# A change to a kernel

A Trainium2 kernel in Tile. Each change is traced through the code before it is run; then its result is given, and at the end why.

## The inputs

From the reference program:

~~~python
D_MODEL = 1024
BATCH = 1
SEQ = 128
DEPTH = 2
DEC_BATCH = 1
DEC_SEQ = 512
PAST_LEN = 128
GRID_W = 64
DH = 64
NA_HEADS = 8
NA_WIN_ROWS = 8
NA_WIN_COLS = 16
GQA_HEADS = 8
GQA_KV = 2
SWA_HEADS = 8
SWA_KV = 2
SWA_WINDOW = 128
ML_HEADS = 4
ML_DH = 128
ML_CHUNK = 64
Q_BLOCK = 128
N_BRANCH = 4
BRANCH_W = NA_HEADS * DH
D_FF = ((8 * D_MODEL // 3 + 255) // 256) * 256
ROPE_BASE = 10000.0
NORM_EPS = 1e-6
IN_SIZES = (NA_HEADS * DH, NA_HEADS * DH, NA_HEADS * DH,
            GQA_HEADS * DH, GQA_KV * DH, GQA_KV * DH,
            SWA_HEADS * DH, SWA_KV * DH, SWA_KV * DH,
            ML_HEADS * ML_DH, ML_HEADS * ML_DH, ML_HEADS * ML_DH, ML_HEADS * ML_DH, 2 * ML_HEADS, 2 * ML_HEADS,
            N_BRANCH * D_MODEL)
N_IN = sum(IN_SIZES)
ML_F_OFFSET = sum(IN_SIZES[:14])
kernel_name = 'hybrid_flow_trunk_step'
~~~

The reference program's inputs, by name, type and shape:

~~~text
x_prompt: float32 [1, 128, 1024]
x_sample: float32 [1, 512, 1024]
cache_na_kv: float32 [1, 2, 2, 128, 8, 64]
cache_gqa_kv: float32 [1, 2, 2, 128, 2, 64]
cache_swa_kv: float32 [1, 2, 2, 128, 2, 64]
state_mlstm_C: float32 [1, 2, 2, 4, 128, 128]
state_mlstm_n: float32 [1, 2, 2, 4, 128]
state_mlstm_m: float32 [1, 2, 2, 4]
c: float32 [1, 1024]
c_ctx: float32 [1024]
w_mod: float32 [2, 1024, 6144]
b_mod: float32 [2, 6144]
norm1_g: float32 [2, 1024]
norm2_g: float32 [2, 1024]
w_in: float32 [2, 1024, 9232]
b_in: float32 [2, 9232]
na_rpb: float32 [2, 8, 15, 31]
gqa_q_g: float32 [2, 64]
gqa_k_g: float32 [2, 64]
swa_sink: float32 [2, 8]
mlstm_norm_g: float32 [2, 512]
w_branch: float32 [2, 4, 512, 1024]
w_out: float32 [2, 1024, 1024]
w_ffn_in: float32 [2, 1024, 5632]
w_ffn_out: float32 [2, 2816, 1024]
final_norm_g: float32 [1024]
~~~

## The kernel

This version passes the check below. Parts that the changes do not touch are left out, as marked.

~~~python
from contextlib import ExitStack
import numpy as np
import concourse.bass as bass
import concourse.tile as tile
from concourse import mybir
from concourse.masks import make_identity
from concourse._compat import with_exitstack
from concourse.tile_scheduler import get_on_chip_tiles_written_by_instruction
F32 = mybir.dt.float32
F32R = mybir.dt.float32r
AF = mybir.ActivationFunctionType
ALU = mybir.AluOpType
AX = mybir.AxisListType
P = 128
D = 1024
KT = 8
NS = 512
NP = 128
NTOK = 640
NTT = 5
DFF = 2816
NFF = 22
GRID = 64
EPS = 1e-6
BIG = 1e30
QS = 0.125
MS = float(np.float32(128 ** -0.5))
EARLY, LATE = ((0, 256),), ((256, 384),)
GROUPS = EARLY + LATE
ORDER = (2, 3, 4, 0, 1)
O_AQ, O_AK, O_AV = 0, 512, 1024
O_BQ, O_BK, O_BV = 1536, 2048, 2176
O_CQ, O_CK, O_CV = 2304, 2816, 2944
O_MQ, O_MK, O_MV, O_MO = 3072, 3584, 4096, 4608
O_MI, O_MF, O_G = 5120, 5128, 5136
FM = {}
FM_COLS = []
def _fm(name, start):
    FM[name] = len(FM_COLS)
    FM_COLS.append(np.arange(start, start + 128))
for _p in range(4):
    _fm(("Aq", _p), O_AQ + 128 * _p)
    _fm(("Ak", _p), O_AK + 128 * _p)
    _fm(("Av", _p), O_AV + 128 * _p)
for _p in range(4):
    _fm(("Bq", _p), O_BQ + 128 * _p)
_fm("Ck", O_CK)
_fm("Cv", O_CV)
for _p in range(4):
    _fm(("Cq", _p), O_CQ + 128 * _p)
for _p in range(4):
    _fm(("Dq", _p), O_MQ + 128 * _p)
    _fm(("Dk", _p), O_MK + 128 * _p)
for _i in range(4):
    for _j in range(8):
        _fm(("G", _i, _j), O_G + 1024 * _i + 128 * _j)
NFM = len(FM_COLS)
TM0_COLS = np.arange(O_BK, O_BK + 256)
TMD_COLS = [np.concatenate([np.arange(O_MV + 128 * h, O_MV + 128 * h + 128),
                            np.arange(O_MO + 128 * h, O_MO + 128 * h + 128)]
                           + ([np.arange(O_MI, O_MI + 16)] if h == 0 else [])) for h in range(4)]
S_N1, S_N2, S_GQ, S_GK, S_MG, S_SINK, S_BM = NFM, NFM + 8, NFM + 16, NFM + 17, NFM + 18, NFM + 22, NFM + 30
NSM = NFM + 62
FF_SPLIT = (6, 6, 5, 5)
WPRI = 20000
NPRI = 2000
BGRATES = (1.5, 0.5)
RATES = (1.0, 0.7, 1.1, 1.1)
def _block_plan():
    plan, off = {}, 0
    def add(key, x):
        nonlocal off
        plan[key] = (off, x)
        off += P * x
    for j in range(NFM):
        add(("fm", j), 1024)
    for hf in range(2):
        add(("tm0", hf), 1024)
    for h in range(4):
        for hf in range(2):
            add(("tmd", h, hf), 4 * len(TMD_COLS[h]))
    for i in range(4):
        for jj in range(4):
            add(("br", i, jj), 1024)
    for n in range(4):
        for hf in range(2):
            add(("wo", n, hf), 1024)
    for j in range(2 * NFF):
        add(("fi", j), 1024)
    k0 = 0
    for g, cnt in enumerate(FF_SPLIT):
        for n in range(4):
            k = 0
            while k < cnt:
                c = min(4, cnt - k)
                add(("fo", g, n, k), c * 256)
                k += c
        k0 += cnt
    return plan, off
PLAN, WLEN = _block_plan()
def pack_weights(w_in, w_branch, w_out, w_ffn_in, w_ffn_out):
    L = w_in.shape[0]
    flat = np.empty((L, WLEN), np.float32)
    def put(l, key, a):
        off, x = PLAN[key]
        flat[l, off:off + P * x] = a.reshape(P * x)
    def kmajor(a):
        kt = a.shape[0] // P
        return np.ascontiguousarray(a.reshape(kt, P, a.shape[1]).transpose(1, 0, 2))
    for l in range(L):
        for j, cols in enumerate(FM_COLS):
            put(l, ("fm", j), kmajor(w_in[l][:, cols[0]:cols[-1] + 1]))
        t0 = w_in[l][:, TM0_COLS]
# ... lines 114 to 130 left out
        k0 = 0
        for g, cnt in enumerate(FF_SPLIT):
            for n in range(4):
                k = 0
# ... lines 135 to 141 left out
def natten_layout(rpb):
    L = rpb.shape[0]
# ... lines 144 to 146 left out
    kinds = ((0, ("E", 0)), (1, (0, 1)), (3, ("E", 2)))
    for kind, (blk, tl) in enumerate(kinds):
        for ti, t in enumerate(tl):
            cols = tiles[t]
            for q in range(P):
# ... lines 152 to 183 left out
def trunk(ctx: ExitStack, tc: tile.TileContext, a: dict, depth: int):
    nc = tc.nc
    V, S, G, T, SY = nc.vector, nc.scalar, nc.gpsimd, nc.tensor, nc.sync
    def pool(name, bufs, **k):
        return ctx.enter_context(tc.tile_pool(name=name, bufs=bufs, **k))
# ... lines 189 to 191 left out
    def ring(name, n, shape, dt=F32, pl=cp):
        tiles = [pl.tile(shape, dt, name=f"{name}{i}") for i in range(n)]
        at = [-1]
        def take():
            at[0] += 1
            return tiles[at[0] % n]
        return take
    class Slots:
        follow = {}
        def __init__(self, name, n, width):
            self.name, self.width = name, width
            self.pools = [pool(f"{name}{i}", 1) for i in range(n)]
            self.free = list(range(n))
            self.where, self.last, self.count = {}, {}, 0
        def take(self, dt=F32):
            assert self.free, f"no {self.name} buffer is free"
            i = self.free.pop(0)
            self.count += 1
            t = self.pools[i].tile([P, self.width], dt, tag=f"{self.name}{i}", name=f"{self.name}{i}_{self.count}")
            self.where[t.name] = i
            if i in self.last:
                Slots.follow[t.name] = self.last[i]
            self.last[i] = t.name
            return t
        def give(self, *ts):
            for t in ts:
                assert self.where[t.name] not in self.free
                self.free.append(self.where[t.name])
    Slots.follow = {}
    def after(ins, prev, why):
        tc.add_manual_dep(ins, prev.name, mybir.DependencyInfo(mybir.DependencyClass.NoSync, mybir.DependencyReason.DATA),
                          reason=why)
    def queue():
        last = [None]
        def start(dst, src):
            SY.dma_start(dst, src)
            ins = list(nc.cur_bb.bb.instructions)[-1]
            if last[0] is not None:
                after(ins, last[0], "loads in the order of the trace")
            last[0] = ins
        return start
    def in_trace_order():
        first = {}
        for ins in list(nc.cur_bb.bb.instructions):
            for t in get_on_chip_tiles_written_by_instruction(ins):
                first.setdefault(t.name, ins)
                if t.name in Slots.follow:
                    after(ins, first[Slots.follow[t.name]], "buffers in the order of the trace")
    def arena(name, counts):
        at = {n: 0 for n in counts}
        tiles = {n: cp.tile([P, n * cnt], F32, name=f"{name}{n}") for n, cnt in counts.items()}
        def take(n, parts=P):
            x = n * (at[n] % counts[n])
            at[n] += 1
            return tiles[n][0:parts, x:x + n]
        return take
# ... lines 248 to 255 left out
    t512 = ring("t", 2, [P, 512])
    ta512 = ring("ta", 1, [P, 512])
    f640 = ring("f", 3, [P, NTOK])
    p640 = ring("P", 4, [P, NTOK])
# ... lines 260 to 266 left out
    def r32(t, n=1280):
        return t[:, :n]
    ident = cp.tile([P, P], F32, name="ident")
    make_identity(nc, ident)
    sel = cp.tile([P, 4], F32, name="sel")
    V.memset(sel, 0.0)
    V.memset(sel[:, 0:4:3], 1.0)
    mhalf = cp.tile([P, 10], F32, name="mhalf")
    V.memset(mhalf, -0.5)
    cmask = cp.tile([P, 768], F32, name="cmask")
    tri = (cmask[:, P:2 * P], cmask[:, 4 * P:5 * P])
    tab = cp.tile([P, 2 * NS], F32, name="tab")
    sm = cp.tile([P, NSM], F32, name="sm")
    nsink = cp.tile([P, 8], F32, name="nsink")
    zif = cp.tile([P, NTT, 16], F32, name="zif")
    cols = cp.tile([P, NTT, 8, 4], F32, name="mcols")
    decb = cp.tile([P, 2, 4, NTT], F32, name="decb")
    modc = cp.tile([P, 2, 2, KT], F32, name="modc")
    modr = cp.tile([P, 2, 2, KT, 2], F32, name="modr")
    bone = cp.tile([P, 2], F32, name="bone")
    csil = cp.tile([P, KT, 2], F32, name="csil")
# ... lines 288 to 290 left out
    hT = cp.tile([P, KT, 2, NTOK], F32R, name="hT")
    bg = [0.0, 0.0, []]
    def bg_steps(n):
        while n > 0 and bg[2]:
            if next(bg[2][0], None) is None:
                bg[2].pop(0)
            else:
                n -= 1
    def tick():
        bg[1] += bg[0]
        bg_steps(int(bg[1]))
        bg[1] -= int(bg[1])
    def wload(l, key, piece=512, load=SY.dma_start):
        off, x = PLAN[key]
        with tc.high_priority(offset=WPRI):
            raw = raw_ring()
            load(raw[:, :x], a["wflat"][l, off:off + P * x].rearrange("(p x) -> p x", p=P))
            out = []
            for s0 in range(0, x, piece):
# ... lines 310 to 313 left out
                out.append((hi, lo))
        return out
    def run(gen):
        for _ in gen:
            tick()
    def mm3(ps, kn, lhs, rhs):
        for k in range(kn):
            T.matmul(ps, lhs(k, 0), rhs(k, 0), start=(k == 0), stop=False)
            T.matmul(ps, lhs(k, 0), rhs(k, 1), start=False, stop=False)
            T.matmul(ps, lhs(k, 1), rhs(k, 0), start=False, stop=(k == kn - 1))
            if k % 4 == 3 and k < kn - 1:
                yield
    def fm(pieces, kn, mov, cb, groups=GROUPS):
        for (c0, n) in groups:
            ps = acc()
            yield from mm3(ps[:, :n], kn,
                           lambda k, w: pieces[k // 4][w][:, (k % 4) * P:(k % 4 + 1) * P],
                           lambda k, w: mov(k, w, c0, n))
            cb(ps, c0, n)
            yield
    def hmov(k, w, c0, n):
        return hT[:, k, w, c0:c0 + n]
    def fm_in(l, name, cb):
        yield from fm(wload(l, ("fm", FM[name])), KT, hmov, cb)
    def tm(pieces, per, kn, n, lhs, cb, tts=range(NTT)):
        for tt in tts:
            ps = acc()
            yield from mm3(ps[:, :n], kn, lambda k, w: lhs(k, w, tt),
                           lambda k, w: pieces[k // per][w][:, (k % per) * n:(k % per + 1) * n])
            cb(ps, tt)
            yield
    def hlhs(k, w, tt):
        return hT[:, k, w, tt * P:(tt + 1) * P]
    def split(hi, lo, src):
        i = S.copy(hi, src)
        V.tensor_tensor(lo, src, hi.bitcast(F32), ALU.subtract)
        return i
    def rsqrt(dst, ss, n, scale, take=smallb):
        t = take(n)
        V.tensor_scalar(t, ss, scale, EPS, ALU.mult, ALU.add)
        G.tensor_tensor(dst, t, mhalf[:, :n], ALU.pow)
    gt_d = [dp.tile([2, 2, D], F32, name=f"gt_d{l}") for l in range(depth)]
    def mod_slice(ch):
        w, s = ch // 6, (ch // 2) % 3
        return modr[:, w, s, 4 * (ch % 2):4 * (ch % 2) + 4, :]
    def adaln_acc(accs, w, kk, first=False):
        for v in range(2):
            s = csil[:, kk, v:v + 1]
            if first or kk == 0:
                V.tensor_scalar(accs[v][:, :512], w, s, None, ALU.mult)
            else:
                V.scalar_tensor_tensor(accs[v][:, :512], w, s, accs[v][:, :512], ALU.mult, ALU.add)
    def adaln_cols(dst, accs):
        for v in range(2):
            ps = (bT if v else bS)()
            for j in range(4):
                T.transpose(ps[:, j * P:(j + 1) * P], accs[v][:, P * j:P * j + P], ident)
            V.tensor_reduce(dst(v), ps.rearrange("p (j n) -> p j n", j=4), AX.X, ALU.add)
    def adaln_chunk(l, ch):
        gate = (ch // 2) % 3 == 2
        accs = [ofs.take() for _ in range(2)]
        slots = [(qs, qs.take()), (ofs, ofs.take()), (ofs, ofs.take())]
        bufs = [slots[0][1][:, 0:512], slots[1][1][:, :512], slots[0][1][:, 512:1024], slots[2][1][:, :512]]
        def load(k):
            if k < KT:
                SY.dma_start(bufs[k % 4], a["w_mod"][l, P * k:P * k + P, 512 * ch:512 * ch + 512])
            elif gate and k == KT:
                for v in range(2):
                    SY.dma_start(bufs[0][4 * v:4 * v + 4, :P],
                                 a["b_mod"][l, 512 * ch:512 * ch + 512].rearrange("(j n) -> j n", n=P))
        for k in range(3):
            load(k)
        yield True
        for k in range(KT):
            adaln_acc(accs, bufs[k % 4], k)
            load(k + 3)
            yield True
        if gate:
            col = smallb(10)[:, :8]
            adaln_cols(lambda v: col[:, 4 * v:4 * v + 4], accs)
            yield True
            ps = acc()
            T.transpose(ps[:8, :P], col, ident)
            V.tensor_tensor(bufs[1][0:8, :P], ps[:8, :P], bufs[0][0:8, :P], ALU.add)
            for v in range(2):
                SY.dma_start(gt_d[l][ch // 6, v, 512 * (ch % 2):512 * (ch % 2) + 512].rearrange("(j n) -> j n", n=P),
                             bufs[1][4 * v:4 * v + 4, :P])
        else:
            adaln_cols(lambda v: mod_slice(ch)[:, :, v], accs)
        have.add((l, ch))
        ofs.give(*accs)
        for pl, t in slots:
            pl.give(t)
        yield True
    def smalls(l):
        SY.dma_start(sm, a["smalls"][l])
    def start():
        big = bigs.take()
        xs = [big[:, tt * D:(tt + 1) * D] for tt in range(NTT)]
        xT = [ms.take() for _ in range(4)]
        held = [(pl, pl.take()) for pl, n in ((ks, 6), (qs, 3)) for _ in range(n)]
        bufs = [(x()[:, :512], y()[:, :512]) for x, y in ((f640, f640), (f640, ta512), (p640, p640), (p640, p640))]
        bufs += [(t[:, 0:512], t[:, 512:1024]) for t in [t for _, t in held] + xs]
        order = (0, 2, 1, 3)
        q = queue()
        def load(at):
            src = a["w_mod"][0, 256 * (at % 4):256 * (at % 4) + 256, 512 * order[at // 4]:512 * order[at // 4] + 512]
            with tc.high_priority(offset=4 * WPRI):
                for k in range(2):
                    q(bufs[at][k], src[P * k:P * k + P])
        def x_load(tt):
            with tc.high_priority(offset=4 * WPRI):
                q(xs[tt], a["x_sample"][tt * P:(tt + 1) * P, :] if tt < 4 else a["x_prompt"])
        def x_norm(tt):
            x = xs[tt]
            r = norm_r(norm_sum(x, 512, D, norm_sum(x, 0, 512)))
            V.tensor_scalar(x, x, r, None, ALU.mult)
            for hf in range(2):
                ps = (bT if hf else bS)()
                for k in range(4):
                    T.transpose(ps[:, k * P:(k + 1) * P], x[:, (4 * hf + k) * P:(4 * hf + k + 1) * P], ident)
                for k in range(2):
                    S.copy(xT[2 * hf + k].rearrange("p (k n) -> p k n", k=2)[:, :, tt * P:(tt + 1) * P],
                           ps[:, 2 * k * P:2 * (k + 1) * P].rearrange("p (k n) -> p k n", k=2))
        for tt in range(NTT):
            x_load(tt)
        for at in range(8):
            load(at)
        with tc.high_priority(offset=3 * WPRI):
            q(sm, a["smalls"][0])
            first = [wload(0, ("fm", FM[("Aq", 0)]), load=q)]
        for at in range(8, 12):
            load(at)
        with tc.high_priority(offset=3 * WPRI):
            first.append(wload(0, ("fm", FM[("Ak", 0)]), load=q))
        load(12)
        for tt in range(NTT):
            x_norm(tt)
            if tt < 3:
                load(13 + tt)
        for x, ch in enumerate(order):
            accs = [ofs.take() for _ in range(2)]
            ps = acc()
            nv = 4 if x < 3 else 2
            for k in range(KT):
                w = bufs[4 * x + k // 2][k % 2]
                if k < nv:
                    adaln_acc(accs, w, k)
                else:
                    T.matmul(ps[:2], csil[:, k, :], w, start=(k == nv), stop=False)
            for v in range(2):
                T.matmul(ps[:2], sel[:, 2 * v:2 * v + 2], accs[v][:, :512], start=False, stop=(v == 1))
            V.tensor_copy(accs[0][:2, :512], ps[:2])
            pc = acc()
            for j in range(4):
                T.transpose(pc[:, 2 * j:2 * j + 2], accs[0][:2, P * j:P * j + P], ident[:2, :2])
            V.tensor_copy(mod_slice(ch), pc[:, 0:8].rearrange("p (j v) -> p j v", j=4))
            ofs.give(*accs)
            if x % 2 == 0:
                continue
            k0 = 2 * x - 2
            mod_cols(0, slice(k0, k0 + 4))
            for k in range(k0, k0 + 4):
                z = xT[k // 2][:, NTOK * (k % 2):NTOK * (k % 2) + NTOK]
                h = f640()
                for v, c0, c1 in ((0, 0, NS), (1, NS, NTOK)):
                    S.activation(h[:, c0:c1], z[:, c0:c1], AF.Identity, bias=modc[:, 1, v, k:k + 1],
                                 scale=modc[:, 0, v, k:k + 1])
                V.tensor_copy(hT[:, k, 0, :], h)
                V.tensor_tensor(hT[:, k, 1, :], h, hT[:, k, 0, :].bitcast(F32), ALU.subtract)
# ... lines 484 to 486 left out
        ms.give(*xT)
        return first
    def mod_cols(w, kt=slice(0, KT)):
        at = S_N2 if w else S_N1
        b0 = S_BM + 16 * w
        for v in range(2):
            V.tensor_tensor(modc[:, 1, v, kt], modr[:, w, 0, kt, v], sm[:, b0:b0 + 8][:, kt], ALU.add)
            V.tensor_tensor(modc[:, 0, v, kt], modr[:, w, 1, kt, v], sm[:, b0 + 8:b0 + 16][:, kt], ALU.add)
            V.scalar_tensor_tensor(modc[:, 0, v, kt], modc[:, 0, v, kt], 1.0, sm[:, at:at + 8][:, kt], ALU.add, ALU.mult)
    def norm_sum(x, c0, c1, ss=None):
        junk = t512()
        s1 = ssq(1)
        S.activation(junk[:, :c1 - c0], x[:, c0:c1], AF.Square, accum_out=s1)
        if ss is None:
            V.tensor_scalar(s1, s1, 1.0 / D, EPS, ALU.mult, ALU.add)
        else:
            V.scalar_tensor_tensor(s1, s1, 1.0 / D, ss, ALU.mult, ALU.add)
        return s1
    def norm_r(ss):
        r = smallb(1)
        G.tensor_tensor(r, ss, mhalf[:, 0:1], ALU.pow)
        return r
    def norm_front(x, ss, pl):
        xq = pl.take()
        V.tensor_scalar(xq[:, :D], x, norm_r(ss), None, ALU.mult)
        return xq
    def norm_back(xq, tt, pl, buf=f640):
        v = 1 if tt == 4 else 0
        for hf in range(2):
# ... lines 516 to 519 left out
            for k in range(4):
                kt = 4 * hf + k
                out, z, sc, sh = h[:, k * P:(k + 1) * P], ps[:, k * P:(k + 1) * P], modc[:, 0, v, kt:kt + 1], modc[:, 1, v, kt:kt + 1]
                if k < 3:
                    S.activation(out, z, AF.Identity, bias=sh, scale=sc)
                else:
                    V.tensor_scalar(out, z, sc, sh, ALU.mult, ALU.add)
# ... lines 527 to 532 left out
    def norm_tm(xs, n, pieces, per, kn, lhs, gt, st, pl, w):
        fronts = []
        res = residual(xs, gt, n)
        if n == 3 and w is not None:
            mod_cols(w)
        def cb(ps, tt):
            with tc.high_priority(offset=NPRI):
                done_tile(ps, tt)
        def done_tile(ps, tt):
            res(ps, tt)
            if n:
                st[tt] = norm_sum(xs[tt], 256 * n if n > 1 else 0, 256 * n + 256, st.get(tt))
            if n == 3:
                if w is None:
                    final(xs[tt], st[tt], tt)
                    return
                if fronts:
                    norm_back(*fronts.pop())
                fronts.append((norm_front(xs[tt], st[tt], pl), tt, pl))
        run(tm(pieces, per, kn, 256, lhs, cb, ORDER))
        return lambda: norm_back(*fronts.pop(), t512) if fronts else None
    x_d = dp.tile([NTT, P, D], F32, name="x_d")
    def x_load(l):
        big = bigs.take()
        xs = [big[:, tt * D:(tt + 1) * D] for tt in range(NTT)]
        for tt in range(NTT):
            if l == 0:
                SY.dma_start(xs[tt], a["x_sample"][tt * P:(tt + 1) * P, :] if tt < 4 else a["x_prompt"])
            else:
                SY.dma_start(xs[tt], x_d[tt])
        return big, xs
    def put_q(qt, r):
        for h in range(2):
            a0, b0 = 64 * h, 64 - 64 * h
            S.copy(qt[a0:a0 + 64, h, :], r[a0:a0 + 64, :])
            V.tensor_tensor(qt[b0:b0 + 64, h, :], r[a0:a0 + 64, :], qt[a0:a0 + 64, h, :].bitcast(F32), ALU.subtract)
    def put_k(src, half, kh, kl, dup_lo):
        o = 64 - half
        S.copy(kh[half:half + 64], src)
        S.copy(kh[o:o + 64], src)
        V.tensor_tensor(kl[half:half + 64], src, kh[half:half + 64].bitcast(F32), ALU.subtract)
        if dup_lo:
            V.tensor_tensor(kl[o:o + 64], src, kh[half:half + 64].bitcast(F32), ALU.subtract)
    def pt_evac(ps, n):
        hi, lo = pth_ring(), ptl_ring()
        S.copy(hi[:, :n], ps[:, :n])
        V.tensor_tensor(lo[:, :n], ps[:, :n], hi[:, :n].bitcast(F32), ALU.subtract)
        return hi, lo
    def o_evac(po, n, pieces):
        t = ta512()
        S.copy(t[:64, :n], po[64:128, :n])
        for out, view in pieces:
            V.tensor_tensor(out, view(po[0:64, :n]), view(t[:64, :n]), ALU.add)
    def o_done(d, i):
        d["big"] = bigs.take(F32R)
        oT = d["oT"] = d["big"].rearrange("p (k w n) -> p k w n", k=4, w=2)
        for kt in range(4):
            of = d["of"].pop((i, kt))
            split(oT[:, kt, 0, :], oT[:, kt, 1, :], of)
            ofs.give(of)
    def pipeline(units):
        rest = None
        for unit in units:
# ... lines 596 to 598 left out
            steps, after = unit
            for x, step in enumerate(steps):
                step()
                if x == 0 and rest:
                    rest()
                yield
# ... lines 605 to 607 left out
    def prompt_unit(qt, kph, kpl, vp, kind, scal, ofull):
        st = {}
        def qk():
            ps = bS()
            for h in range(2):
                q = qt[:, h, NS:NTOK]
                T.matmul(ps[:, h * P:(h + 1) * P], q, kph(h), start=True, stop=False)
                T.matmul(ps[:, h * P:(h + 1) * P], q, kpl(h), start=False, stop=True)
            pv = ps[:, :256].rearrange("p (h k) -> p h k", h=2)
            m = small(2)
# ... lines 618 to 629 left out
            for h in range(2):
                S.activation(pb[:, h * P:(h + 1) * P], ps[:, h * P:(h + 1) * P], AF.Exp,
                             bias=m[:, h:h + 1], scale=sc[h], accum_out=l[:, h:h + 1])
            if kind == "C":
                e = small(2)
# ... lines 635 to 640 left out
        def tr():
            pt = bT()
            for h in range(2):
                T.transpose(pt[:, h * P:(h + 1) * P], st["pb"][:, h * P:(h + 1) * P], ident)
            st["hl"] = pt_evac(pt, 256)
        def pv():
            hi, lo = st["hl"]
            po = bO()
            for h in range(2):
                T.matmul(po[:, h * P:(h + 1) * P], vp(h), hi[:, h * P:(h + 1) * P], start=True, stop=False)
                T.matmul(po[:, h * P:(h + 1) * P], vp(h), lo[:, h * P:(h + 1) * P], start=False, stop=True)
            o_evac(po, 256, [(ofull[64 * h:64 * h + 64, NS:NTOK], lambda z, h=h: z[:, h * P:(h + 1) * P])
                             for h in range(2)])
        return qk, tr, pv
    def a_proj(l, p, d, big=None, hook=None, first=None):
        held = (ks.take(F32R), ks.take(F32R), ms.take(F32R), ms.take(F32R), qs.take(F32R))
        vt = r32(held[0]).rearrange("p (t h x) -> p t h x", t=5, h=2)
# ... lines 658 to 662 left out
        d[("A", p)] = (vt, kpr, vpr, kts, qt, held)
        def perm_evac(f, bias, scale, keys):
            fk = f[:, :NS].rearrange("p (t r c) -> p t r c", t=4, c=16)
            fe = f[:, :P].rearrange("p (r g c) -> p r g c", g=2, c=8)
            def cb(ps, c0, n):
# ... lines 668 to 670 left out
                if keys:
                    for rr in range(rows):
                        S.activation(fk[:, 1:4, r0 + rr, :], src[:, rr, 8:56].rearrange("p (t c) -> p t c", c=16),
                                     AF.Identity, bias=bias, scale=scale)
                    s8 = ps[:, :256].rearrange("p (r e c) -> p r e c", r=rows, c=8)
                    S.activation(fe[:, r0:r0 + rows], s8[:, :, ::7, :], AF.Identity, bias=bias, scale=scale)
                else:
                    S.activation(fk[:, :, r0:r0 + rows, :].rearrange("p t r c -> p r t c"),
                                 src.rearrange("p r (t c) -> p r t c", c=16), AF.Identity, bias=bias, scale=scale)
                if n > 256:
                    S.activation(f[:, NS:NTOK], ps[:, 256:384], AF.Identity, bias=bias, scale=scale)
            return cb
        cvt = f640()
        SY.dma_start(cvt[:, :P], a["ck_na"][l, 128 * p:128 * p + 128, :])
        SY.dma_start(cvt[:, P:2 * P], a["cv_na"][l, :, 128 * p:128 * p + 128])
        for h in range(2):
            put_k(cvt[64 * h:64 * h + 64, :P], 64 * h, kts[h][:, 0, :P], kts[h][:, 1, :P], False)
        split(vt[:, 0, :, 0:64], vt[:, 0, :, 64:128], cvt[:, P:2 * P].rearrange("p (h x) -> p h x", h=2))
        bq = smallb(1)
# ... lines 690 to 692 left out
        f = f640()
        wq, wk = first or [wload(l, ("fm", FM[(x, p)])) for x in ("Aq", "Ak")]
        for groups in (LATE, EARLY) if big is not None else (GROUPS,):
            yield from fm(wq, KT, hmov, perm_evac(fq, bq, QS, False), groups)
            if hook:
                hook()
                hook = None
            if big is None:
                put_q(qt, fq)
            yield from fm(wk, KT, hmov, perm_evac(f, sm[:, FM[("Ak", p)]:FM[("Ak", p)] + 1], 1.0, True), groups)
        if big is not None:
            put_q(qt, fq)
            bigs.give(big)
        for h in range(2):
            put_k(f[64 * h:64 * h + 64, :NS], 64 * h, kts[h][:, 0, P:], kts[h][:, 1, P:], False)
            put_k(f[64 * h:64 * h + 64, NS:], 64 * h, kpr[:, h, 0], kpr[:, h, 1], True)
        pc = acc()
# ... lines 710 to 726 left out
        split(vpr[:, :, 0:64], vpr[:, :, 64:128], ko)
        if first:
            SY.dma_start(tab, a["rope"])
            SY.dma_start(cmask, a["cmask"])
            SY.dma_start(bone, a["bone"])
    def a_attn(l, d):
# ... lines 733 to 735 left out
        def head(p, h):
# ... lines 737 to 739 left out
            def qk(blocks):
# ... lines 741 to 747 left out
                for b in blocks:
                    q = qt[:, h, b * P:(b + 1) * P]
                    ps = bS()
                    for (k0, k1, d0) in segs[b]:
                        T.matmul(ps[:, d0:d0 + k1 - k0], q, kts[h][:, 0, k0:k1], start=True, stop=False)
                        T.matmul(ps[:, d0:d0 + k1 - k0], q[s0:s0 + 64], kts[h][s0:s0 + 64, 1, k0:k1], start=False,
                                 stop=True)
                    pb = p640()
                    m = small(1)
                    l_ = small(1)
                    V.tensor_tensor_reduce(out=pb[:, :384], in0=ps[:, :384], in1=bias[:, (0, 1, 1, 2)[b], :], scale=1.0,
                                           scalar=-3e38, op0=ALU.add, op1=ALU.max, accum_out=m)
                    V.tensor_scalar(m, m, -1.0, None, ALU.mult)
# ... lines 761 to 766 left out
            def tr(i):
                pt = bT()
                for x, (b, c) in enumerate(batches[i]):
                    T.transpose(pt[:, x * P:(x + 1) * P], st["P"][b][:, c * P:(c + 1) * P], ident)
                st["hl"].append(pt_evac(pt, 512))
            def pv(i):
# ... lines 773 to 776 left out
                for w in range(2):
                    if i == 0:
                        T.matmul(po, vt[:, 0, h, :], hl[w], start=(w == 0), stop=False)
                    elif i == 1:
                        T.matmul(po[:, :256], vt[:, 2, h, :], hl[w][:, :256], start=False, stop=False)
                        T.matmul(po[:, 256:], vt[:, 4, h, :], hl[w][:, 256:], start=False, stop=False)
                    else:
                        T.matmul(po[:, 128:384], vt[:, 3, h, :], hl[w][:, :256], start=False, stop=False)
                        T.matmul(po.rearrange("p (b n) -> p b n", b=4)[:, ::3, :], vt[:, 1, h, :],
                                 hl[w][:, 256:].rearrange("p (b n) -> p b n", b=2), start=False, stop=(w == 1))
            def end():
                pv(2)
                o_evac(st["po"], 512, [(d["of"][(0, p)][s0:s0 + 64, :NS].rearrange("p (r b c) -> p b r c", b=4, c=16)[:, b],
                                        lambda z, b=b: z[:, b * P:(b + 1) * P].rearrange("p (r c) -> p r c", c=16))
                                       for b in range(4)])
            def two():
                tr(1)
                pv(0)
            def three():
                tr(2)
                pv(1)
# ... lines 798 to 806 left out
                def end(pv=fns[2], held=held, p=p):
                    pv()
                    ks.give(*held[0:2])
                    ms.give(*held[2:4])
                    qs.give(held[4])
                    done.add(f"A-attn{p}")
                yield fns[:2], end
        yield from pipeline(units())
    def rope(f):
        t1 = t512()
        V.stream_shuffle(t1[:, :NS], f[:, :NS], [(i + 16) % 32 for i in range(32)])
        V.tensor_tensor(t1[:, :NS], t1[:, :NS], tab[:, NS:2 * NS], ALU.mult)
        V.tensor_tensor(f[:, :NS], f[:, :NS], tab[:, :NS], ALU.mult)
        V.tensor_tensor(f[:, :NS], t1[:, :NS], f[:, :NS], ALU.add)
    def kv_slots():
        held = [ks.take(F32R) for _ in range(4)]
        kh, kl = [r32(t).rearrange("p (g n) -> p g n", g=2) for t in held[:2]]
        vt = r32(held[2]).rearrange("p (t g x) -> p t g x", t=5, g=2)
        pr = r32(held[3], 768)
        return dict(kh=kh, kl=kl, vt=vt, kpr=pr[:, :512].rearrange("p (w g n) -> p w g n", w=2, g=2),
                    vpr=pr[:, 512:768].rearrange("p (g x) -> p g x", g=2), held=held)
    def ctx_kv(l, st, name, at):
        cvt = f640()
        SY.dma_start(cvt[:, :P], a["ck_" + name][l])
        SY.dma_start(cvt[:, P:2 * P], a["cv_" + name][l])
        for g in range(2):
            put_k(cvt[64 * g:64 * g + 64, :P], 64 * g, st["kh"][:, g, at:at + P],
                  st["kl"][:, g, at:at + P], True)
        split(st["vt"][:, 0, :, 0:64], st["vt"][:, 0, :, 64:128], cvt[:, P:2 * P].rearrange("p (g x) -> p g x", g=2))
    def k_out(st, f, pieces):
        for g in range(2):
            src = f[64 * g:64 * g + 64]
            for (c0, n, at) in pieces:
                put_k(src[:, c0:c0 + n], 64 * g, st["kh"][:, g, at:at + n], st["kl"][:, g, at:at + n], True)
            put_k(src[:, NS:], 64 * g, st["kpr"][:, 0, g], st["kpr"][:, 1, g], True)
    def b_proj(l, d):
# ... lines 843 to 873 left out
        def turn(tt):
            pt = acc()
            T.transpose(pt[:, :P], zs[tt][:, :P], ident)
            S.activation(f[:, tt * P:(tt + 1) * P], pt[:, :P], AF.Identity, scale=sm[:, S_GK:S_GK + 1])
        yield from tm(pieces, 2, KT, 256, hlhs, cb)
        yield
# ... lines 880 to 912 left out
    def gq_proj(l, br, p, d):
# ... lines 914 to 918 left out
        if br == "B":
# ... lines 920 to 924 left out
            def cb(ps, c0, n):
                S.activation(sq[:, c0:c0 + n], ps[:, :n], AF.Square, bias=sm[:, jb:jb + 1])
                S.activation(f[:, c0:c0 + n], ps[:, :n], AF.Identity, bias=bq, scale=gs)
            yield from fm_in(l, ("Bq", p), cb)
            pn = acc()
# ... lines 930 to 933 left out
        else:
            bq = smallb(1)
            V.tensor_scalar(bq, sm[:, jb:jb + 1], -QS, None, ALU.mult)
            yield from fm_in(l, ("Cq", p), lambda ps, c0, n: S.activation(f[:, c0:c0 + n], ps[:, :n], AF.Identity, bias=bq, scale=-QS))
        rope(f)
        put_q(qt, f)
        d[(br, p)] = (qt, rs, qslot)
    def gq_attn(l, br, d):
# ... lines 942 to 946 left out
        def block(p, b, po):
# ... lines 948 to 955 left out
            def qk(h):
                if h == 0 and b == 0:
                    d["of"][(i, p)] = ofs.take()
                q = qt[:, h, b * P:(b + 1) * P]
                pb = p640()
                if br == "B":
                    mm = small(2)
                    r = rs[:, 2 * b + h:2 * b + h + 1]
                    for x, (k0, k1) in enumerate(((0, 320), (320, 640))):
                        ps = bS()
                        T.matmul(ps[:, :k1 - k0], q, st["kh"][:, g, k0:k1], start=True, stop=False)
                        T.matmul(ps[:, :k1 - k0], q, st["kl"][:, g, k0:k1], start=False, stop=True)
                        V.tensor_tensor_reduce(out=pb[:, k0:k1], in0=ps[:, :k1 - k0], in1=r.broadcast_to([P, k1 - k0]),
                                               scale=1.0, scalar=(-3e38 if x == 0 else mm[:, 0:1]), op0=ALU.mult,
                                               op1=ALU.max, accum_out=mm[:, x:x + 1])
                    V.tensor_scalar(m[:, h:h + 1], mm[:, 1:2], -1.0, None, ALU.mult)
                    S.activation(pb, pb, AF.Exp, bias=m[:, h:h + 1], accum_out=l_[:, h:h + 1])
                else:
                    ps = bS()
                    T.matmul(ps[:, :nk], q, st["kh"][:, g, c0:c0 + nk], start=True, stop=False)
                    T.matmul(ps[:, :nk], q, st["kl"][:, g, c0:c0 + nk], start=False, stop=True)
                    hh = 2 * p + h
                    V.tensor_tensor_reduce(out=pb[:, :nk], in0=ps[:, :nk], in1=cmask[:, mo:mo + nk], scale=1.0,
                                           scalar=nsink[:, hh:hh + 1], op0=ALU.add, op1=ALU.min,
                                           accum_out=m[:, h:h + 1])
                    S.activation(pb[:, :nk], pb[:, :nk], AF.Exp, bias=m[:, h:h + 1], scale=-1.0,
                                 accum_out=l_[:, h:h + 1])
                u["P"].append(pb)
# ... lines 984 to 991 left out
                        V.tensor_scalar(u["P"][h][:, :nk], u["P"][h][:, :nk], l_[:, h:h + 1], None, ALU.mult)
            def tr(x):
                tl = tiles[2 * x:2 * x + 2]
                pt = bT()
                for y in range(len(tl)):
                    for h in range(2):
                        T.transpose(pt[:, (2 * y + h) * P:(2 * y + h + 1) * P],
                                    u["P"][h][:, (2 * x + y) * P:(2 * x + y + 1) * P], ident)
                u["hl"].append(pt_evac(pt, 256 * len(tl)))
            def pv(x):
                if x == 0 and b % 2 == 0:
                    po[0] = bO()
                out = po[0][:, 256 * (b % 2):256 * (b % 2) + 256]
                for y, t in enumerate(tiles[2 * x:2 * x + 2]):
                    for w in range(2):
                        T.matmul(out, st["vt"][:, t, g, :], u["hl"][x][w][:, 256 * y:256 * y + 256],
                                 start=(x == 0 and y == 0 and w == 0), stop=(2 * x + y == len(tiles) - 1 and w == 1))
                if x == nb - 1 and b % 2 == 1:
                    of = d["of"][(i, p)]
                    o_evac(po[0], 512, [(of[64 * h:64 * h + 64, 128 * (b - 1):128 * (b + 1)].rearrange("p (b n) -> p b n", b=2),
# ... lines 1012 to 1028 left out
                def end(pv=fns[2], qslot=qslot, p=p):
                    pv()
                    qs.give(qslot)
                    done.add(f"{br}-attn{p}")
# ... lines 1033 to 1058 left out
    mdr = [dp.tile([8, NTOK], F32, name=f"mdr{l}") for l in range(depth)]
    ddr = [dp.tile([8, NTT], F32, name=f"ddr{l}") for l in range(depth)]
    def d_rows(l, d):
# ... lines 1062 to 1073 left out
        S.activation(e, e, AF.Ln, bias=1.0)
# ... lines 1075 to 1090 left out
        for dr in range(2):
# ... lines 1092 to 1096 left out
            def rng(c):
                if dr == 0:
                    return slice(c * P, (c + 1) * P)
                lo = c * P
                return slice(lo + P - 1, lo - 1 if lo else None, -1)
            def last(c):
                x = c * P + (P - 1 if dr == 0 else 0)
                return slice(x, x + 1)
# ... lines 1105 to 1121 left out
            V.tensor_tensor(b, b, M, ALU.add)
            S.activation(b, b, AF.Exp, scale=-1.0)
            V.tensor_scalar(M, M, -1.0, None, ALU.mult)
            wi = f_r
# ... lines 1126 to 1147 left out
    def d_proj(l, h, d):
# ... lines 1149 to 1153 left out
        yield from fm_in(l, ("Dq", h), lambda ps, c0, n: S.activation(qk[:, 0, c0:c0 + n], ps[:, :n], AF.Identity, bias=sm[:, jq:jq + 1]))
        yield from fm_in(l, ("Dk", h), lambda ps, c0, n: S.activation(qk[:, 1, c0:c0 + n], ps[:, :n], AF.Identity, bias=bk, scale=MS))
        vs = held[1]
        va = vs[:, :645].rearrange("p (t x) -> p t x", t=NTT)
# ... lines 1158 to 1164 left out
        def cb(ps, tt):
            V.tensor_tensor(va[:, tt, :128], ps[:, :128], bias[:, :128], ALU.add)
            V.tensor_tensor(so[:, tt, :], ps[:, 128:256], bias[:, 128:256], ALU.add)
            if h == 0:
                V.tensor_tensor(zif[:, tt, :], ps[:, 256:272], bias[:, 256:272], ALU.add)
        yield from tm(pieces, 2, KT, n, hlhs, cb)
        S.activation(so, so, AF.Tanh, scale=0.5)
        d[("D", h)] = (qk, va, so, held)
    def d_attn(l, d):
        need = {0: (0, 1, 2, 4), 1: (3, 2, 1, 4)}
        def head(h):
            qk, va, so, held = d[("D", h)]
            st = {}
            def weights():
                st["slot"] = ks.take()
                num = st["num"] = st["slot"][:, :1290].rearrange("p (c d x) -> p c d x", c=NTT, d=2)
                W = st["W"] = num[:, :, :, :P]
                for dr in range(2):
                    SY.dma_start(W[:, :, dr, :], mdr[l][4 * dr + h:4 * dr + h + 1, :].rearrange("o (c n) -> o c n", c=NTT)
                                 .broadcast_to([P, NTT, P]))
            def states():
                CS = st["CS"] = [p640()[:, :516].rearrange("p (c x) -> p c x", c=4) for _ in range(2)]
                for dr, c in ((0, 0), (1, 3)):
                    SY.dma_start(CS[dr][:, c, :P], a["state_C"][l, dr, h])
                    SY.dma_start(CS[dr][:, c, P:P + 1], a["state_n"][l, dr, h].rearrange("(p o) -> p o", o=1))
            def exps(dr):
                for c in range(NTT):
                    w_ = st["W"][:, c, dr, :]
                    V.scalar_tensor_tensor(w_, w_, cols[:, c, dr, h:h + 1], tri[dr], ALU.add, ALU.subtract)
                S.activation(st["W"][:, :, dr, :], st["W"][:, :, dr, :], AF.Exp)
# ... lines 1195 to 1211 left out
            def state(x):
                for dr in range(2):
                    c = need[dr][x]
                    c2 = c + 1 if dr == 0 else c - 1
                    ps = bS()
                    T.matmul(ps[:, :129], st["kws"][dr][:, x, :], va[:, c, :], start=True, stop=True)
                    V.scalar_tensor_tensor(st["CS"][dr][:, c2, :], st["CS"][dr][:, c, :], decb[:, dr, h, c:c + 1],
                                           ps[:, :129], ALU.mult, ALU.add)
            def final():
                cf = ta512()
                for dr in range(2):
                    ps = bS()
                    T.matmul(ps[:, :129], st["kws"][dr][:, 3, :], va[:, 4, :], start=True, stop=True)
                    S.copy(cf[:, 256 * dr:256 * dr + 129], ps[:, :129])
                    SY.dma_start(a["ml_C"][l, dr, h], cf[:, 256 * dr:256 * dr + 128])
                    SY.dma_start(a["ml_n"][l, dr, h].rearrange("(p o) -> p o", o=1),
                                 cf[:, 256 * dr + 128:256 * dr + 129])
# ... lines 1229 to 1265 left out
            def end():
                ofull = d["of"][(3, h)] = ofs.take()
                for (c0, n) in ((0, 4), (4, 1)):
                    pk = bT()
                    for c in range(c0, c0 + n):
                        T.transpose(pk[:, (c - c0) * P:(c - c0 + 1) * P], st["y"][:, c], ident)
                    S.activation(ofull[:, c0 * P:(c0 + n) * P], pk[:, :n * P], AF.Identity,
                                 scale=sm[:, S_MG + h:S_MG + h + 1])
                qs.give(held[0])
                ks.give(held[1], st["slot"])
                done.add(f"D-attn{h}")
# ... lines 1277 to 1322 left out
        yield
    def merge(l, i, jj, d, first, last):
        if first:
            d["m"].append(ms.take())
# ... lines 1327 to 1337 left out
            def cb(ps, c0, n):
                out = mt if first else gate
                V.scalar_tensor_tensor(out[:, c0:c0 + n], gate[:, c0:c0 + n], 1.0, ps[:, :n], ALU.add, ALU.mult)
                if not first:
                    G.tensor_tensor(mt[:, c0:c0 + n], mt[:, c0:c0 + n], gate[:, c0:c0 + n], ALU.add)
# ... lines 1343 to 1354 left out
    def gate_rows(l, w):
        assert {(l, 6 * w + 4), (l, 6 * w + 5)} <= have
        gts = [p640() for _ in range(4)]
        for n in range(4):
            for v in range(2):
                SY.dma_start(gts[n][:, 256 * v:256 * v + 256],
                             gt_d[l][w, v:v + 1, 256 * n:256 * n + 256].broadcast_to([P, 256]))
        return gts
    def residual(xs, gt, n):
        def cb(ps, tt):
            v = 1 if tt == 4 else 0
            t = t512()
            V.tensor_tensor(t[:, :256], ps[:, :256], gt[:, 256 * v:256 * v + 256], ALU.mult)
            (V if n == 3 else G).tensor_tensor(xs[tt][:, 256 * n:256 * n + 256], xs[tt][:, 256 * n:256 * n + 256],
                                               t[:, :256], ALU.add)
        return cb
# ... lines 1371 to 1405 left out
        def mg(i, jj, needs=(), rate=0.0):
            def gen():
                if i == 2 and jj == 0 and l == 0:
                    bg[0] = BGRATES[0]
                    bg[2] += [adaln_chunk(0, ch) for ch in range(4, 10)]
                yield from merge(l, i, jj, d, i == 0, i == 2)
            return f"M{i}{jj}", needs, rate, gen()
        def o_gen(i):
            o_done(d, i)
            yield
# ... lines 1416 to 1464 left out
                def silu(ps, c0, n):
                    S.activation(sg[:, c0:c0 + n], ps[:, :n], AF.Silu)
                def cb(ps, c0, n):
                    V.tensor_tensor(sg[:, c0:c0 + n], ps[:, :n], sg[:, c0:c0 + n], ALU.mult)
                    split(at[:, 0, c0:c0 + n], at[:, 1, c0:c0 + n], sg[:, c0:c0 + n])
# ... lines 1470 to 1492 left out
                def lhs(k, w, tt):
                    return acts[k][0][:, w, tt * P:(tt + 1) * P]
# ... lines 1495 to 1507 left out
    def final(x, ss, tt):
        out = ks.take()
        r = norm_r(ss)
        for hf in range(2):
            sl = slice(512 * hf, 512 * hf + 512)
            V.scalar_tensor_tensor(out[:, sl], x[:, sl], r, fin[0][:, sl], ALU.mult, ALU.mult)
            SY.dma_start((a["y_sample"][tt * P:(tt + 1) * P] if tt < 4 else a["y_prompt"])[:, sl], out[:, sl])
    first = (None, None, start())
    for l in range(depth):
        first = layer(l, *first)
    in_trace_order()
def layouts(x_prompt, x_sample, cache_na_kv, cache_gqa_kv, cache_swa_kv, state_mlstm_C, state_mlstm_n, state_mlstm_m,
# ... lines 1520 to 1522 left out
    L = w_in.shape[0]
# ... lines 1524 to 1561 left out
def out_shapes(L):
    return {"y_prompt": (NP, D), "y_sample": (NS, D), "na_kv": (L, 2, P, 512), "gqa_kv": (L, 2, P, 128),
            "swa_kv": (L, 2, P, 128), "ml_C": (L, 2, 4, P, P), "ml_n": (L, 2, 4, P), "ml_m": (L, 2, 4)}
def finish(r, L):
    return (r["y_prompt"].reshape(1, NP, D), r["y_sample"].reshape(1, NS, D), r["na_kv"].reshape(1, L, 2, P, 8, 64),
            r["gqa_kv"].reshape(1, L, 2, P, 2, 64), r["swa_kv"].reshape(1, L, 2, P, 2, 64),
            r["ml_C"].reshape(1, L, 2, 4, P, P), r["ml_n"].reshape(1, L, 2, 4, P), r["ml_m"].reshape(1, L, 2, 4))
def build(ins, L):
    import concourse.bacc as bacc
    nc = bacc.Bacc("TRN2", target_bir_lowering=False, num_devices=1)
    a = {}
    for n, v in ins.items():
        a[n] = nc.dram_tensor(n, v.shape, mybir.dt.from_np(v.dtype), kind="ExternalInput").ap()
    for n, s in out_shapes(L).items():
        a[n] = nc.dram_tensor(n, s, F32, kind="ExternalOutput").ap()
    with tile.TileContext(nc, schedule_with_timeline_sim=True) as tc:
        trunk(tc, a, L)
    return nc
def kernel(**inputs):
    from concourse.bass_utils import run_bass_kernel_spmd
    ins = layouts(**inputs)
    L = ins["smalls"].shape[0]
    nc = build(ins, L)
    r = run_bass_kernel_spmd(nc, [ins], core_ids=[0]).results[0]
    return finish(r, L)
~~~

## The check

Each version is built for the chip and then run in the instruction-level simulator with its race detector on. The run must end, and the outputs must be finite and agree with the reference within bounds. A version can fail by a data race, a semaphore race, a deadlock, NaN or inf, wrong values, a read of memory that it has not written, or a refusal by the build. The simulator fills memory that was never written with NaN and refuses most reads of bytes that still belong to an earlier tile. Tile gives a tile its slot at its first write; tiles of one tag take their slots in the order in which the code first writes them, while other ready work may be reordered; a deadlock over slots is found when the kernel is built. The race detector takes semaphore waits and drains, with what follows from them, as order. Queue order serves between TensorE's matmuls and transposes, except in the row-tile case below; on another engine it does not order a compute instruction's write after an earlier compute instruction's read, whatever the distance. It also counts as data races, when nothing orders them, two engines on one PSUM bank and 32-partition quadrant, reads included; two matmuls from different row tiles of one tiling mode into one bank and quadrant; and two Pool instructions in which different Q7 cores both read or both write the same 16 partitions, the cores being counted from each operand's start partition. A wait on an engine's compute instruction covers its earlier compute instructions. Most reads of SBUF or PSUM bytes last written under another tensor's name are refused, padding included.

## Change 1, to the kernel above

~~~diff
--- before.py
+++ after.py
@@ -64,7 +64,7 @@
 FF_SPLIT = (6, 6, 5, 5)
 WPRI = 20000
 NPRI = 2000
-BGRATES = (1.5, 0.5)
+BGRATES = (0.8, 0.5)
 RATES = (1.0, 0.7, 1.1, 1.1)
 def _block_plan():
     plan, off = {}, 0
@@ -356,13 +356,13 @@
     def mod_slice(ch):
         w, s = ch // 6, (ch // 2) % 3
         return modr[:, w, s, 4 * (ch % 2):4 * (ch % 2) + 4, :]
-    def adaln_acc(accs, w, kk, first=False):
-        for v in range(2):
+    def adaln_acc(accs, w, kk, engines=(V, V)):
+        for v, e in enumerate(engines):
             s = csil[:, kk, v:v + 1]
-            if first or kk == 0:
-                V.tensor_scalar(accs[v][:, :512], w, s, None, ALU.mult)
+            if kk == 0:
+                e.tensor_scalar(accs[v][:, :512], w, s, None, ALU.mult)
             else:
-                V.scalar_tensor_tensor(accs[v][:, :512], w, s, accs[v][:, :512], ALU.mult, ALU.add)
+                e.scalar_tensor_tensor(accs[v][:, :512], w, s, accs[v][:, :512], ALU.mult, ALU.add)
     def adaln_cols(dst, accs):
         for v in range(2):
             ps = (bT if v else bS)()
@@ -385,7 +385,7 @@
             load(k)
         yield True
         for k in range(KT):
-            adaln_acc(accs, bufs[k % 4], k)
+            adaln_acc(accs, bufs[k % 4], k, (V, G))
             load(k + 3)
             yield True
         if gate:
~~~

### Trace

1. The diff, hunk by hunk.
   - `BGRATES` goes from `(1.5, 0.5)` to `(0.8, 0.5)`. This is the rate given to `bg[0]` when `mg(2, 0)` starts in layer 0.
   - `adaln_acc` loses `first` and gains `engines=(V, V)`. The v loop issues `e.tensor_scalar` when `kk == 0`, else `e.scalar_tensor_tensor`, over `accs[v][:, :512]`, `w`, and `csil[:, kk, v:v + 1]`.
   - `adaln_chunk` passes `(V, G)`, so `accs[1]` is produced on GpSimd. No tag, bank, shape or index changes.

2. Does a caller still use `first`? The printed calls are `adaln_acc(accs, w, k)` in `start` and the one in `adaln_chunk`; neither passes it. In `start`, `nv` is 4 or 2 and k begins at 0, so the first accumulation of each chunk takes the `kk == 0` branch. The default tuple is evaluated at the `def`, after `V, S, G, T, SY = ...` has run. The signature is consistent.

3. Operands of the new GpSimd instructions. `accs` are `ofs.take()` tiles. The four `bufs` are slices of one `qs` tile and two `ofs` tiles. `csil` comes from `cp.tile`, like `tab` and `sm`, which DMAs write. `Slots` builds its pools with no PSUM space, so `accs` and `bufs` are SBUF. The rule that GpSimd cannot touch PSUM (the Trainium skill, PSUM page) is not met by any operand. All are fp32, 128 partitions, 512 elements, with a `[128, 1]` scalar. The Trainium skill describes GpSimd as doing elementwise work, but does not say whether this fused two-op form is accepted there. That leaves a residual doubt and no printed line showing refusal.

4. Who writes the bytes before the first read? For k = 0, G writes `accs[1][:, :512] = w * s`, with no old accumulator read. For k = 1, G reads those 512 columns and buffer 1, written by `load(1)`. At k = 4, `bufs[0]` holds the DMA from `load(4)`, issued after k = 1's accumulation. At k = 7, `bufs[3]` was written by `load(7)`, issued after k = 4. `adaln_cols` transposes columns 0..511 only. No unwritten column is read.

5. Is buffer reuse ordered now that two engines read each weight block? After step k, `load(k + 3)` overwrites `bufs[(k + 3) % 4]`, the buffer last used by step k-1. Its readers are now one V and one G instruction. Tile records both accesses under the tile's name, so the DMA gets a wait for each. For k = 1 the load of row block 4 overwrites buffer 0 after V and G of k = 0. In the gate case `load(8)` is called at k = 5, after block 4's use, and writes `bufs[0][0:8, :128]` with b_mod. Block 4 was consumed by both engines at k = 4, and that hazard is tracked in the same way.

6. Does the accumulator chain hold on GpSimd? Consecutive Pool instructions are no barrier between Q7 cores (the Trainium skill, GPSIMD Engine Reference). Here `accs[1]`, `w`, `csil` and the output all start at partition 0 and span 128. Core k reads and writes partitions 16k to 16k+15 in every one of these instructions. Neighbouring Pool work such as `G.tensor_tensor(mt...)`, residual adds and `rsqrt` also starts at partition 0 in the printed lines. No two cores meet on one 16-partition group. The dependent reads of `accs[1]` are ordinary tracked tile dependencies.

7. The handover of `accs[1]`. `T.transpose(..., accs[v]...)` reads it on TensorE, so a G to PE wait is generated. `ofs.give(*accs)` comes after, and the next taker's first write is placed after release of all accessors, G's included. `in_trace_order` adds NoSync edges between first writes of successive tiles in one slot. The first write of `accs[1]` is now on G, and the edge points backwards in trace order, so it cannot close a cycle by itself. DVE and GpSimd may contend for the shared port, which costs time only.

8. Values. The same multiply by scalar and add happen in fp32 in the same k order. GpSimd's ordinary elementwise path computes in fp32, so any difference is rounding. Finite, close values follow.

9. Does the slower rate starve a consumer? A chunk yields 1 + 8 + 1 = 10 times, or 11 with a gate. Chunks 4 and 5 are gates: 22 steps. Chunks 6 to 9 add 40, giving 62. At 1.5 that is about 42 ticks; at 0.8 it is about 78. `gate_rows(0, 0)` asserts chunks 4 and 5 in `have`, needing about 28 ticks.

10. How many ticks exist? With two feature blocks per `jj`, one i = 2 merge is about 2 × (4 + 2) = 12 ticks, so four give about 48 before the output projection. That covers 28. `mod_cols(1)` in `norm_tm` at n == 3 needs chunks 6 to 9. The n = 0..2 passes yield 5 × 2 each, 30 ticks, for roughly 78, close to 62 / 0.8 = 77.5. The merge body, `drive` and the body of `layer` are partly left out, so extra ticks from concurrent streams or a draining `bg_steps` cannot be counted. This is tight but meets the need on the visible count.

11. Do slots run out because a chunk lives longer? Each running chunk holds four `ofs` and one `qs`; chunks run one at a time because `bg_steps` advances only `bg[2][0]`. Peak use per chunk is unchanged, but the last ones now overlap the output projection. `ofs` tiles of the branches are given back in `o_done`, before their merges. The pool sizes and the `pl` of `norm_front` are left out, so no shortage can be shown.

12. Weighing. No printed line yields a race, stale read or bad value. The riskiest new access is G's read of `bufs[k % 4]` against the DMA of `load(k + 4)`, closed by Tile's tracking of both readers before that DMA. The remaining risks are the pacing margin of step 10, where a miss would make `mod_cols(1)` read unwritten `modr`, and acceptance of the fused form on GpSimd. Neither is shown to fail. The forecast is that this version passes.

Verdict before the run: it passes the check (chance of passing: 74 in 100).

### Result

The version was refused by the build.

~~~text
ValueError: I-8296: Engine Pool is invalid for TensorScalarPtr instruction. Must be DVE. A scalar_tensor_tensor runs only on the Vector engine (DVE), and the compiler refuses the program. Use nc.vector.scalar_tensor_tensor
  line 301, in tick: bg_steps(int(bg[1]))
  line 295, in bg_steps: if next(bg[2][0], None) is None:
  line 388, in adaln_chunk: adaln_acc(accs, bufs[k % 4], k, (V, G))
  line 365, in adaln_acc: e.scalar_tensor_tensor(accs[v][:, :512], w, s, accs[v][:, :512], ALU.mult, ALU.add)
~~~

## Trying a fix

Step 3 of the trace left this open as the fused form on GpSimd. The `(V, G)` passed by `adaln_chunk` binds `e` to `G` for v = 1, so from k = 1 `e.scalar_tensor_tensor` reaches Pool, where the build allows only DVE. GpSimd needs separate multiply and add instructions.

~~~diff
--- before.py
+++ after.py
@@ -362,4 +362,7 @@
             if kk == 0:
                 e.tensor_scalar(accs[v][:, :512], w, s, None, ALU.mult)
+            elif e is G:
+                e.tensor_scalar(w, w, s, None, ALU.mult)
+                e.tensor_tensor(accs[v][:, :512], accs[v][:, :512], w, ALU.add)
             else:
                 e.scalar_tensor_tensor(accs[v][:, :512], w, s, accs[v][:, :512], ALU.mult, ALU.add)
~~~

The `tensor_scalar` of k = 0 on `G` was already accepted, and `G.tensor_tensor` is used elsewhere. The product overwrites `w` only after V has read it, which Tile orders, and block k is dead after its step, so no buffer is added. `load(k + 3)` waits for the block's last users. What remains is the pacing at 0.8: chunks 6 to 9 may miss `mod_cols(1)`, a risk the refusal hid. A pass is more likely. Chance of passing: 75 in 100.

The patched version passed the check.

The run confirms that the unfused pair builds on `G` and that this version, with its rate of 0.8, passes the check; it was not run on a chip. The patch cures the fault and keeps the accumulation of `accs[1]` on GpSimd. It gives up the fused step and one overlap: `G` now overwrites `w`, so it must follow V's read of that block. The pass does not show how wide the pacing margin is.

## Why change 1 failed

The deciding rule comes from the build's message: the fused `scalar_tensor_tensor` runs only on the Vector engine. That its two halves may be issued on GpSimd as a `tensor_scalar` and a `tensor_tensor` is shown by the patched version, which built and passed. Before the change `adaln_acc` named `V` outright in both branches, so no caller could send the fused form elsewhere. `start` is still protected by the default `(V, V)`.

On a chip. The build refuses this version, so no program exists and nothing reaches a chip.

The trace in hindsight. Step 3 went wrong. It ended with "a residual doubt and no printed line showing refusal", and step 12 then forecast a pass. Memory, dtype and partition range were checked, but legality of the opcode on the engine was left open and counted in favour. The printed kernel held a strong hint: every `scalar_tensor_tensor` in it is called on `V`, while the `G` calls printed are only `G.tensor_tensor`, with `ALU.pow` or `ALU.add`. The residual even picks its engine with `(V if n == 3 else G).tensor_tensor`, and `merge` uses `V.scalar_tensor_tensor` followed by `G.tensor_tensor` for the add.

Step 4 described k = 1 on G as a running instruction; it cannot be built. Step 10 named a second doubt, the pace of chunks 6 to 9 at 0.8. The patched version keeps that rate and the yields of each chunk, and it passed, so the slower rate did not break the check. The count of about 78 ticks against 77.5 remains an estimate over partly left-out code.

To carry over. When a change moves an instruction to another engine through a parameter, check each opcode that the parameter reaches, in every branch, against that engine. A kernel that issues the fused `scalar_tensor_tensor` only on `V` and gives `G` only `tensor_tensor` is a warning against the move.
